# A change to a kernel

A Trainium2 kernel in raw Bass. Each change is traced through the code before it is run; then its result is given, and at the end why.

## The inputs

From the reference program:

~~~python
D_MODEL = 1024
BATCH = 1
SEQ = 256
DEPTH = 2
CHUNK = 64
Q_BLOCK = 128
EPS = 1e-6
N_A_LAYERS = DEPTH // 2
N_B_LAYERS = DEPTH - N_A_LAYERS
A_HEADS = 6
A_HEAD_DIM = 128
A_WIDTH = A_HEADS * A_HEAD_DIM
CONV_K = 4
B_HEADS = 6
QK_NOPE = 128
QK_ROPE = 64
V_HEAD = 128
Q_LORA = 256
KV_LORA = 256
B_WIDTH = B_HEADS * V_HEAD
ROPE_THETA = 10000.0
N_MEM = 256
MEM_HEADS = 4
MEM_HEAD_DIM = 64
MEM_WIDTH = MEM_HEADS * MEM_HEAD_DIM
D_FF = 2816
MIX_WIDTH = A_WIDTH + MEM_WIDTH
A_IN = 4 * A_WIDTH + 2 * A_HEADS + MEM_WIDTH
B_IN = Q_LORA + MEM_WIDTH
DEPTH_2 = 1
SSM_EXPAND = 2
SSM_D_INNER = SSM_EXPAND * D_MODEL
SSM_HEAD_DIM = 64
SSM_HEADS = SSM_D_INNER // SSM_HEAD_DIM
SSM_GROUPS = 8
SSM_HEADS_PER_GROUP = SSM_HEADS // SSM_GROUPS
SSM_STATE = 128
SSM_CONV = 4
SSM_CHUNK = 128
SSM_CONV_DIM = SSM_D_INNER + 2 * SSM_GROUPS * SSM_STATE
ATT_HEADS = 8
ATT_HEAD_DIM = 128
ATT_WIDTH = ATT_HEADS * ATT_HEAD_DIM
MOBA_BLOCK = 256
MOBA_TOPK = 3
N_BRANCHES = 2
LN_EPS = 1e-5
def setup_inputs(seed=0):
    out = dict(first_inputs(seed))
    for name, value in second_inputs(seed + 1).items():
        if name != "x":
            out[name + "_2"] = value
    for name, value in third_inputs(seed + 2).items():
        if name != "x":
            out[name + "_3"] = value
    return out
def setup_inputs(seed=0):
    import zlib
    import numpy as np
    out = dict(_drawn_inputs(seed))
    spreads = {}
    factors = {'mem_norm': 7.171,
     'b_q_norm': 6.995,
     'kv_in_norm': 4.39,
     'kv_lat_norm': 4.418,
     'ffn_norm_3': 6.903,
     'mix_norm_3': 22.776,
     'b_scale_3': 3.243}
    for name, (base, spread) in spreads.items():
        noise = np.random.default_rng([zlib.crc32(name.encode()), seed]).standard_normal(out[name].shape)
        drawn = base * np.exp(spread * noise) if base else spread * noise
        out[name] = __import__('jax').numpy.asarray(drawn.astype(out[name].dtype))
    for name, factor in factors.items():
        out[name] = (out[name] * factor).astype(out[name].dtype)
    return out
~~~

## The kernel

This version passes the check below. Parts that the changes do not touch are left out, as marked.

~~~python
from contextlib import ExitStack, contextmanager
import numpy as np
import concourse.bass as bass
from concourse import mybir
F32 = mybir.dt.float32
F32R = mybir.dt.float32r
I32 = mybir.dt.int32
ALU = mybir.AluOpType
ACT = mybir.ActivationFunctionType
AX_X = mybir.AxisListType.X
P = 128
D = 1024
# ... lines 13 to 20 left out
LEAD = 3
# ... lines 22 to 24 left out
NH = 6
DK = 128
MEM = 256
MH, MD = 4, 64
ROPE = 64
LAT = 256
GRP = 8
HPG = 4
SH = GRP * HPG
# ... lines 34 to 79 left out
    def up(self, by=1):
        self.sent += by
        return self.sem, by
class Core:
    def __init__(self, nc, ctx, A):
        self.nc, self.ctx, self.A = nc, ctx, A
# ... lines 86 to 95 left out
        self.acc = ctx.enter_context(nc.psum_tensor("acc", [P, 4, 512], F32))
# ... lines 97 to 100 left out
        self.params = self.sb("params", [P, 4 * P])
        self.head_rows = self.sb("ssm_rows", [P, 3, SH])
        self.landed = [self.lasting(f"weights_landed_{s}") for s in range(SLOTS)]
        self.rounded = ctx.enter_context(nc.semaphore("weights_rounded"))
        self.split = ctx.enter_context(nc.semaphore("weights_split"))
# ... lines 106 to 109 left out
        self.turned, self.fed_hi, self.fed = (self.lasting("input_" + s) for s in ("turned", "rounded", "split"))
# ... lines 111 to 126 left out
    def c(self, name):
        a, b = CONSTS[name]
        return self.const[:, a:b]
    def count_of(self, name):
        if name not in self.semaphores:
            self.semaphores[name] = Count(self.ctx.enter_context(self.nc.semaphore(name)))
        return self.semaphores[name]
# ... lines 134 to 152 left out
    def rows(self, w, r0, kc):
# ... lines 154 to 159 left out
        _, kc, cols, _ = self.items[n]
        return self.raw[:, n % SLOTS, 0:kc * cols]
    def item(self, n):
        _, kc, cols, _ = self.items[n]
        return [w[:, n % SLOTS, 0:kc * cols].rearrange("p (k n) -> p k n", k=kc) for w in (self.wh, self.wl)]
    def load_weights(self, sp, upto=None):
        while self.issued < min(len(self.items), self.taken + SLOTS if upto is None else upto):
# ... lines 167 to 171 left out
            for cols, src in parts:
                sp.dma_start(self.raw_item(n).rearrange("p (k n) -> p k n", k=kc)[:, :, cols], src).then_inc(*landed.up(16))
            self.landing.append(landed.sent)
            self.issued += 1
    def round_weights(self, act, upto):
        upto = min(upto, self.taken + LEAD)
        while self.n_rounded < min(len(self.items), upto):
            n = self.n_rounded
            _, kc, cols, gain = self.items[n]
            raw, hi = self.raw_item(n), self.item(n)[0]
            act.wait_ge(self.landed[n % SLOTS].sem, self.landing[n])
            if gain is None:
                last = self.nc.scalar.activation(self.wh[:, n % SLOTS, 0:kc * cols], raw, ACT.Copy)
            else:
                g = self.g[gain[0]]
                for k in range(kc):
                    last = self.nc.scalar.activation(hi[:, k, :], raw[:, k * cols:(k + 1) * cols], ACT.Copy,
                                                     scale=g[:, gain[1] + k:gain[1] + k + 1])
            last.then_inc(self.rounded, 1)
            self.n_rounded += 1
# ... lines 192 to 211 left out
    def project(self, pe, n, out, pair, before=None):
# ... lines 213 to 287 left out
    def last_rows(self, pe, n, pairs, tail, before):
# ... lines 289 to 299 left out
        if tail.early:
            tail.feed.turn(pe, 0)
        before(5)
        self.quarter(pe, n, pairs[0], order[3], False, False).then_inc(self.used, 1)
        if tail.early:
            tail.feed.turn(pe, 1)
# ... lines 306 to 323 left out
class Feed:
    def __init__(self, K, src, order, gain=None, norm=False, row=False):
        self.K, self.src, self.order, self.gain, self.norm, self.row = K, src, order, gain, norm, row
        self.turns_left = 4
    def begin(self, ready, late=False):
        K = self.K
        self.late = late
        self.ready = ready
        self.n, K.feeds = K.feeds, K.feeds + 1
# ... lines 333 to 339 left out
    def turn(self, pe, i):
        K = self.K
        t, half = self.order[i]
        pe.wait_ge(*self.ready(i))
        if i >= 2:
            pe.wait_ge(*K.fed(4 * self.n + i - 1))
        for c in range(4):
            at = half * 512 + c * P
            last = K.nc.tensor.transpose(self.bank(i)[:, c * P:(c + 1) * P], self.src[:, t, at:at + P], K.c("ident"))
        last.then_inc(*K.turned.up())
        self.turns_left -= 1
    def round_quarter(self, act, i):
        K, nc = self.K, self.K.nc
        t, half = self.order[i]
        act.wait_ge(*K.turned(4 * self.n + i + 1))
# ... lines 355 to 365 left out
        K, nc = self.K, self.K.nc
# ... lines 367 to 379 left out
    def square_rows(self, act):
        K, nc = self.K, self.K.nc
        if self.norm:
            for t in range(NT):
# ... lines 384 to 386 left out
                nc.scalar.activation(junk, self.src[:, t, :], ACT.Square, accum_out=K.root[:, t:t + 1])\
# ... lines 388 to 391 left out
    def invert_root(self, dve):
        K, nc = self.K, self.K.nc
# ... lines 394 to 398 left out
        if self.row:
            nc.vector.tensor_tensor(K.diag[:, :, :], K.c("ident").unsqueeze(1).to_broadcast([P, NT, P]),
# ... lines 401 to 407 left out
        K = self.K
# ... lines 409 to 412 left out
        K = self.K
# ... lines 414 to 421 left out
    def before_chunk(self, pe, k):
        if k == 0:
            while self.turns_left > (0 if self.late else 1):
                self.turn(pe, 4 - self.turns_left)
        if k == 2 and self.turns_left:
            self.turn(pe, 3)
# ... lines 428 to 430 left out
    def scalar_part(self, act):
        pass
    def vector_part(self, dve):
        pass
class FeedTail:
    early = True
    def __init__(self, K, feed):
        self.K, self.feed, self.order = K, feed, feed.order
    def begin(self):
        K = self.K
# ... lines 441 to 443 left out
    def reserve(self, e):
        pass
    def sync_part(self, sp):
        pass
    def scalar_part(self, act):
        K, feed = self.K, self.feed
# ... lines 450 to 457 left out
        K, feed = self.K, self.feed
# ... lines 459 to 469 left out
class NormTail:
    early = False
    order = BY_TOKENS
    def __init__(self, K, feed, gain, bias=None, first_tokens=False):
        self.K, self.feed, self.rows = K, feed, [v for v in (gain, bias) if v is not None]
# ... lines 475 to 478 left out
        K = self.K
# ... lines 480 to 484 left out
    def sync_part(self, sp):
        K = self.K
# ... lines 487 to 489 left out
        for i, row in enumerate(self.rows):
# ... lines 491 to 493 left out
        K, nc, feed = self.K, self.K.nc, self.feed
# ... lines 495 to 506 left out
    def vector_part(self, dve, last_item, alpha, scale_of):
        K, nc, feed = self.K, self.K.nc, self.feed
# ... lines 509 to 513 left out
        def norm(t):
# ... lines 515 to 523 left out
            if t == 0:
                dve.wait_ge(*K.rows_loaded(self.loaded_at + 16 * len(self.rows)))
# ... lines 526 to 558 left out
class Input:
    def __init__(self, K, src, chunks=DC, pair=None):
        self.K, self.src, self.chunks = K, src, chunks
        self.hi, self.lo = pair or (K.hi, K.lo)
        self.before = 0
        self.rounded, self.split = K.count_of("source_rounded"), K.count_of("source_split")
    def round_chunk(self, act, c):
        if c == 0:
            self.before = self.rounded.sent
        self.K.nc.scalar.activation(self.hi[:, c % DC, :], self.src[:, c, :], ACT.Copy).then_inc(*self.rounded.up())
    def split_chunk(self, dve, c):
        dve.wait_ge(*self.rounded(self.before + c + 1))
        self.K.nc.vector.tensor_tensor(self.lo[:, c % DC, :], self.src[:, c, :], self.hi[:, c % DC, :].bitcast(F32),
# ... lines 572 to 580 left out
    def sum_row(self, pe):
        pass
    def copy_row(self, act):
        pass
    def await_row(self, dve):
        pass
def plan_ffn(K, gate, up, g0, u0, down, gain, between=None):
    for s in range(NF):
# ... lines 589 to 592 left out
        if s:
            K.rows(down, (s - 1) * FSTEP, 2)
    K.rows(down, (NF - 1) * FSTEP, 2)
def plan_rows(K, w):
    for r in range(0, w.shape[0], 2 * P):
        K.rows(w, r, 2)
def plan_columns(K, w, c0, n, gain=None):
    for c in range(c0, c0 + n, FSTEP):
        K.columns(w, c, min(FSTEP, c0 + n - c), w.shape[0] // P, gain)
# ... lines 602 to 615 stand in the diff
        groups.append((names, v.rearrange("n (c p) -> (n c) p", p=P)))
    K.g, pieces, at = {}, [], 0
    for names, v in groups:
        n = v.shape[0]
        for i, name in enumerate(names):
            K.g[name] = K.params[:, at + i * n // len(names):at + (i + 1) * n // len(names)]
        done = 0
        while done < n:
            k = min(n - done, P - (at + done) % P)
            pieces.append(((at + done) // P, (at + done) % P, k, v[done:done + k, :]))
# ... lines 626 to 637 stand in the diff
            for t in range(NT):
                sp.dma_start(K.x[:, t, :], A["x"][0, t * P:(t + 1) * P, :]).then_inc(*x_loaded[t].up(16))
            K.load_weights(sp)
            sp.dma_start(K.const[:, split_at:], A["consts"][:, split_at:]).then_inc(*K.constants_loaded.up(16))
            for i, row in enumerate((A["a_log_2"], A["dt_bias_2"], A["d_skip_2"])):
                sp.dma_start(K.head_rows[:, i, :], row.rearrange("(a h) -> a h", a=1).to_broadcast([P, SH]))\
                    .then_inc(*K.constants_loaded.up(16))
# ... lines 645 to 652 stand in the diff
            K.round_weights(act, 2)
            feed.square_rows(act)
            K.round_weights(act, LEAD)
# ... lines 656 to 673 stand in the diff
            K.split_weights(dve, LEAD)
def rms_norm(K, src, dst, gain, chunks=DC, squares=None):
    nc = K.nc
    squared, summed, rooted, inverse, normed = (K.count_of("norm_" + s) for s in
                                                ("squared", "summed", "rooted", "inverse", "normed"))
    sq = K.h if squares is None else squares
    with ExitStack() as e, K.stage() as (block, _):
# ... lines 681 to 685 left out
        def _(act):
            for c in range(0, chunks, 2):
                nc.scalar.activation(sq[:, c:c + 2, :], src[:, c:c + 2, :], ACT.Square).then_inc(*squared.up())
# ... lines 689 to 698 left out
        def _(dve):
# ... lines 700 to 702 left out
            for c in range(chunks):
                nc.vector.scalar_tensor_tensor(out=dst[:, c, :], in0=src[:, c, :], scalar=gain[:, c:c + 1],
                                               in1=wide_root[:, 1, :], op0=ALU.mult, op1=ALU.mult).then_inc(*normed.up())
def ffn(K, feed, tail, alpha=1.0, join=True, keys=None, gain_row=None):
    nc, norm = K.nc, feed.norm
    gated, gscaled, silued, hidden, hrounded, hsplit = (K.count_of(s) for s in (
# ... lines 709 to 711 left out
    with ExitStack() as e:
# ... lines 713 to 716 left out
        if gain_row is not None:
            grow = e.enter_context(K.fresh("residual_gain", [P, D], F32))
            gain_loaded, renormed = K.count_of("inputs_loaded"), K.count_of("norm_normed")
        with K.stage(3 * NF + early + late, join=join) as (block, n0):
# ... lines 721 to 736 left out
            def _(pe):
# ... lines 738 to 753 left out
                for s in range(NF):
                    before = feed.before_chunk if s == 0 else None
                    K.arrived(pe, a_item(s))
                    if s >= 2:
                        pe.wait_ge(*(gscaled if norm else silued)(s - 1))
# ... lines 759 to 784 left out
            def _(act):
                feed.copy_row(act)
                for s in range(NF):
# ... lines 788 to 799 left out
                    nc.scalar.activation(sg[:, s % 2, :, :], gr[:, s % 2, :, :] if norm else two(gate_bank(s)), ACT.Silu)\
                        .then_inc(*silued.up())
# ... lines 802 to 822 left out
            def _(dve):
                for s in range(NF):
# ... lines 825 to 830 left out
                    if norm:
                        dve.wait_ge(*gated(s + 1))
                        if s >= 2:
                            dve.wait_ge(*silued(s - 1))
# ... lines 835 to 838 left out
                    dve.wait_ge(*silued(s + 1))
# ... lines 840 to 867 left out
def project_out(K, src, chunks, tail, alpha=1.0, inp=None):
    nc, passed = K.nc, inp
    inp = inp or Input(K, src, chunks=chunks)
    items = chunks // 2
    with ExitStack() as e, K.stage(items, join=passed is not None) as (block, n0):
# ... lines 873 to 916 left out
def project_features(K, src, chunks, dst, pair=None):
    nc = K.nc
    added = K.count_of("output_added")
    inp = Input(K, src, chunks=chunks, pair=pair)
# ... lines 921 to 956 left out
    with K.stage(join=True) as (block, _):
# ... lines 958 to 963 left out
def attend(K, heads, terms, v_of, out_of, scale, mask=None, width=P):
    nc = K.nc
    scored, scaled, maxed, negated, exped, inverse, normed, turned, turned_copied, mixed, copied = (
        K.count_of("attention_" + s) for s in ("scored", "scaled", "maxed", "negated", "exped", "inverse",
                                             "normed", "turned", "turned_copied", "mixed", "copied"))
    with ExitStack() as e:
# ... lines 970 to 973 left out
        rows = lambda h: slice(64 * (h % 2), 64 * (h % 2) + 64) if width == 64 else slice(0, P)
        with K.stage() as (block, _):
# ... lines 976 to 979 left out
            def _(pe):
# ... lines 981 to 991 left out
                for h in range(heads + 1):
                    if h + 2 < heads:
                        scores(h + 2)
                    if h < heads:
# ... lines 996 to 998 left out
                        for t in range(NT):
                            for kt in range(NT):
                                last = nc.tensor.transpose(K.work[:, 2 + h % 2, kt * T + t * P:kt * T + (t + 1) * P],
                                                           p_[:, h % 2, t, kt * P:(kt + 1) * P], K.c("ident"))
                        last.then_inc(*turned.up())
                    if h >= 1:
                        g = h - 1
                        pe.wait_ge(*turned_copied(g + 1))
                        if g >= 2:
                            pe.wait_ge(*copied(g - 1))
                        for kt in range(NT):
                            last = nc.tensor.matmul(K.acc[rows(g), g % 2, 0:T], v_of(g, kt), pT[:, g % 2, kt, :],
# ... lines 1011 to 1013 left out
            def _(dve):
                for h in range(heads + 3):
# ... lines 1016 to 1040 left out
                    if h >= 3:
                        g = h - 3
                        dve.wait_ge(*mixed(g + 1))
                        nc.vector.tensor_copy(out_of(g), K.acc[rows(g), g % 2, 0:T]).then_inc(*copied.up())
            @block.scalar
            def _(act):
                for h in range(heads + 1):
                    if h < heads:
                        act.wait_ge(*negated(h + 1))
                        if h >= 2:
                            act.wait_ge(*turned(h - 1))
# ... lines 1052 to 1055 left out
                    if h >= 1:
                        g = h - 1
                        act.wait_ge(*turned(g + 1))
# ... lines 1059 to 1062 left out
def group_norm(K, src, groups, per, scale_width, floor, combine, scratch, squares):
# ... lines 1064 to 1066 left out
    pairs, columns = groups // 2, groups * NT
    with ExitStack() as e:
        sq, diag = squares, scratch
        col = e.enter_context(K.fresh("norm_columns", [P, 2, columns], F32))
        bank = lambda g: K.work[:, g % 4, :].rearrange("p (a t) -> p a t", a=2)
        steps = len(combine(0, bank(0)))
        with K.stage() as (block, _):
# ... lines 1074 to 1077 left out
            def _(act):
                for g in range(pairs):
                    if g >= 2:
                        act.wait_ge(*summed(g - 1))
                    nc.scalar.activation(sq[:, g % 2, :, :], src[:, 2 * g * per:2 * (g + 1) * per, :], ACT.Square)\
                        .then_inc(*squared.up())
                act.wait_ge(*averaged(1))
                nc.scalar.activation(col[:, 0, :], col[:, 0, :], ACT.Sqrt).then_inc(*rooted.up())
# ... lines 1086 to 1103 left out
            def _(dve):
                def make_diagonals(g):
                    if g >= 2:
                        dve.wait_ge(*rowed(g - 1))
                    nc.vector.tensor_tensor(
                        diag[:, g % 2, :, :], K.c("ident").unsqueeze(1).to_broadcast([P, 2 * NT, P]),
                        col[:, 1, 2 * NT * g:2 * NT * (g + 1)].unsqueeze(2).to_broadcast([P, 2 * NT, P]), ALU.mult)\
                        .then_inc(*spread.up())
                dve.wait_ge(*summed(pairs))
                nc.vector.scalar_tensor_tensor(out=col[:, 0, :], in0=K.acc[:, 0, 0:columns], scalar=1.0 / scale_width, in1=floor,
                                               op0=ALU.mult, op1=ALU.add).then_inc(*averaged.up())
                dve.wait_ge(*rooted(1))
                nc.vector.reciprocal(col[:, 1, :], col[:, 0, :]).then_inc(*inverse.up())
# ... lines 1117 to 1125 left out
def delta_mixer(K, feed):
    nc, A = K.nc, K.A
    N = NH * NT
    with ExitStack() as e:
# ... lines 1130 to 1154 left out
        def row(col):
            return col.unsqueeze(2).to_broadcast([P, N, P])
# ... lines 1157 to 1160 left out
        zeroed, first_tap, tap, silued = (K.count_of("conv_" + s) for s in ("zeroed", "raw_ready", "tap_added", "silued"))
        loaded, emptied = K.count_of("inputs_loaded"), K.count_of("projection_scaled")
# ... lines 1163 to 1168 left out
        turned, copied = K.count_of("transposed"), K.count_of("copied")
        prod = products
        with K.stage(11, join=True) as (block, n0):
            bank = lambda i: K.work[:, i % 3, :]
            two = lambda b: b.rearrange("p (m t) -> p m t", m=2)
            rstd = lambda rows, m: K.rstd[0:rows, 0:T].unsqueeze(1).to_broadcast([rows, m, T])
# ... lines 1175 to 1179 left out
            def _(pe):
# ... lines 1181 to 1192 left out
                def turn(j):
                    if j:
                        pe.wait_ge(*copied(j))
                    src = qkv[:, NH:2 * NH, :] if j < 3 else qkv[:, 2 * NH:3 * NH, :]
                    for i in range(4):
                        hh, t = 2 * (j % 3) + i // 2, i % 2
                        last = nc.tensor.transpose(K.acc[:, 3, i * P:(i + 1) * P], src[:, hh, t * P:(t + 1) * P], K.c("ident"))
                    last.then_inc(*turned.up())
# ... lines 1201 to 1215 left out
                for t in range(NT):
                    last = nc.tensor.transpose(K.work[:, 3, 2 * NH * t:2 * NH * (t + 1)], baT[:, 0, t * P:(t + 1) * P],
                                               K.c("ident")[0:2 * NH, 0:2 * NH])
# ... lines 1219 to 1222 left out
                pe.wait_ge(*inputs(1))
                sum_lengths(0)
                item(5)
                sum_lengths(1)
# ... lines 1227 to 1233 stand in the diff
                pe.wait_ge(*spread(1))
# ... lines 1235 to 1245 stand in the diff
                sum_lengths(4)
                item(9)
                sum_lengths(5)
                item(10)
                pe.wait_ge(*masked_once(1))
                pe.wait_ge(*spread(2))
                spread_rows(K.c("ident"))
                pe.wait_ge(*silued(9))
                turn(3)
                pe.wait_ge(*emptied(11))
                multiply(K.work, qT)
                turn(4)
                turn(5)
            @block.scalar
            def _(act):
                def weigh_first_tap(c):
                    if c >= 2:
                        act.wait_ge(*silued(c - 1))
                    act.wait_ge(*emptied(c + 2))
                    for m in range(2):
                        last = nc.scalar.activation(total[:, c % 2, m, :], pad[:, c % 2, m, 0:T], ACT.Copy,
                                                    scale=taps[0][:, chunk(c) + m:chunk(c) + m + 1])
                    last.then_inc(*first_tap.up())
                def silu(c):
                    act.wait_ge(*tap(6 * (c + 1)))
                    nc.scalar.activation(qkv[:, chunk(c):chunk(c) + 2, :], total[:, c % 2, :, :], ACT.Silu).then_inc(*silued.up())
                    if c < 6:
                        act.wait_ge(*silued(c + 1))
# ... lines 1274 to 1276 left out
                def take(j):
                    act.wait_ge(*turned(j + 1))
                    if j < 3:
                        nc.scalar.activation(ktok[:, 4 * j:4 * j + 4, :].rearrange("p n d -> p (n d)"), K.acc[:, 3, :], ACT.Copy)\
                            .then_inc(*copied.up())
                    else:
                        for i in range(4):
                            n = 4 * (j - 3) + i
                            last = nc.scalar.activation(vtok[:, n, :], K.acc[:, 3, i * P:(i + 1) * P], ACT.Copy, scale=beta[:, n:n + 1])
                        last.then_inc(*copied.up())
                act.dma_start(al[:, 0, :], A["a_A_log"][0:1, :].to_broadcast([P, NH])).then_inc(*loaded.up(16))
                act.dma_start(al[:, 1, :], A["a_dt_bias"][0:1, :].to_broadcast([P, NH])).then_inc(*loaded.up(16))
                K.round_weights(act, n0 + LEAD)
# ... lines 1290 to 1300 stand in the diff
                    if c == 1:
                        act.wait_ge(*inputs(1))
                        nc.scalar.activation(h_t(beta), ba[:, :, 0:NH].rearrange("p t h -> p h t"), ACT.Exp, scale=-1.0)
                        nc.scalar.activation(al[:, 0, :], al[:, 0, :], ACT.Exp)
                        nc.scalar.activation(e_, e_, ACT.Exp).then_inc(*exped.up())
# ... lines 1306 to 1438 left out
        with K.stage() as (block, _):
# ... lines 1440 to 1443 left out
            def _(pe):
                def multiply_first(q):
# ... lines 1446 to 1452 left out
                    for j in range(4):
                        n = 4 * (q % G) + j
                        last = nc.tensor.matmul(first_bank(q)[:, j * P:(j + 1) * P], CT[:, n, :],
                                                K.c("ident") if q < G else X[:, n, :], start=True, stop=True)
# ... lines 1457 to 1472 left out
            def _(dve):
# ... lines 1474 to 1476 left out
                ident = K.c("ident").unsqueeze(1).to_broadcast([P, 4, P])
# ... lines 1478 to 1480 left out
                for q in range(STEPS):
                    r = parts(q)
                    if q < G:
                        dve.wait_ge(*first(q + 1))
                        nc.vector.tensor_tensor(X[:, r, :], ident, four(first_bank(q)), ALU.subtract).then_inc(*updated.up())
                        nc.vector.tensor_tensor(XT[:, r, :], ident, CT[:, r, :], ALU.subtract).then_inc(*updated.up())
# ... lines 1487 to 1537 left out
        with K.stage(3) as (block, n0):
# ... lines 1539 to 1553 left out
            def six(bank0, hh, rows=slice(0, P)):
                return K.work[rows, bank0 + hh // 4, (hh % 4) * P:(hh % 4 + 1) * P]
            def flat(bank0, rows=slice(0, P)):
                return K.work[rows, bank0:bank0 + 2, :].rearrange("p b i -> p (b i)")[:, 0:NH * P]\
# ... lines 1558 to 1634 left out
class MemoryKeys:
    early, late = 0, 4
    def __init__(self, K, e):
        self.K = K
        sb = lambda name, shape, dt=F32: e.enter_context(K.fresh(name, shape, dt))
        self.mem, self.col = sb("mem_tokens", [P, NT, D]), sb("mem_columns", [P, 3, NT])
        self.hi, self.lo = sb("mem_hi", [P, DC, T], F32R), sb("mem_lo", [P, DC, T], F32R)
        self.loaded, self.passed, self.turned = (K.count_of(s) for s in ("inputs_loaded", "projection_passed_on", "transposed"))
# ... lines 1643 to 1654 stand in the diff
            for c in range(4):
                at = half * 512 + c * P
                last = K.nc.tensor.transpose(K.acc[:, j, c * P:(c + 1) * P], self.mem[:, t, at:at + P], K.c("ident"))
            last.then_inc(*self.turned.up())
    def expand(self, pe, n):
        K, nc = self.K, self.K.nc
# ... lines 1661 to 1674 left out
    def prepare(self, act):
        K, nc, col = self.K, self.K.nc, self.col
        act.wait_ge(*self.loaded(16))
        for t in range(NT):
            nc.scalar.activation(self.lo[:, 4 * t:4 * t + 4, :].rearrange("p c i -> p (c i)"), self.mem[:, t, :], ACT.Square,
                                 accum_out=col[:, 0, t:t + 1]).then_inc(*self.squared.up())
        act.wait_ge(*self.squared(NT))
# ... lines 1682 to 1688 stand in the diff
        for t in range(NT):
            nc.vector.tensor_scalar(self.mem[:, t, :], self.mem[:, t, :], col[:, 2, t:t + 1], None, ALU.mult)\
                .then_inc(*self.normed.up())
    def square(self, act):
# ... lines 1693 to 1701 stand in the diff
                                              scale=K.g["mem_norm"][:, at:at + 1])
# ... lines 1703 to 1708 stand in the diff
            for c in range(4):
                at = 4 * half + c
                last = K.nc.vector.scalar_tensor_tensor(
                    out=self.lo[:, at, t * P:(t + 1) * P], in0=K.acc[:, j, c * P:(c + 1) * P],
# ... lines 1713 to 1716 left out
        K, nc = self.K, self.K.nc
# ... lines 1718 to 1722 left out
    def sines(self, act):
        pass
    def angles(self, dve):
        pass
    def tables(self, dve):
        pass
class LatentKeys:
# ... lines 1730 to 1733 left out
    def __init__(self, K, e):
        self.K = K
        sb = lambda name, shape, dt=F32: e.enter_context(K.fresh(name, shape, dt))
        K.k_nope, K.k_rope = sb("k_nope", [P, NH, T]), sb("k_rope", [ROPE, 1, T])
        K.v_mla = sb("v_mla", [P, NT, NH * P])
        K.cos, K.sin = sb("cos", [ROPE, T]), sb("sin", [ROPE, T])
# ... lines 1740 to 1742 left out
        self.loaded, self.scaled, self.passed = (K.count_of(s) for s in (
            "inputs_loaded", "projection_scaled", "projection_passed_on"))
# ... lines 1745 to 1751 left out
        K = self.K
# ... lines 1753 to 1755 left out
        K = self.K
# ... lines 1757 to 1761 left out
        K, nc = self.K, self.K.nc
# ... lines 1763 to 1785 left out
    def prepare(self, act):
        pass
# ... lines 1788 to 1791 left out
        K, nc = self.K, self.K.nc
# ... lines 1793 to 1799 left out
        K, nc = self.K, self.K.nc
# ... lines 1801 to 1814 left out
        K, nc = self.K, self.K.nc
# ... lines 1816 to 1821 left out
        K, nc = self.K, self.K.nc
# ... lines 1823 to 1833 left out
        K, nc, ang, k = self.K, self.K.nc, self.ang, self.turns
# ... lines 1835 to 1852 left out
        K, nc = self.K, self.K.nc
# ... lines 1854 to 1858 left out
def latent_mixer(K, feed, tail):
    nc = K.nc
    HEADS, W = MH + NH, P + ROPE
    with ExitStack() as e:
# ... lines 1863 to 1868 left out
        scored, scaled, maxed, negated, exped, inverse, normed, turned, taken, mixed, rounded, split = (
            K.count_of("attention_" + s) for s in (
                "scored", "scaled", "maxed", "negated", "exped", "inverse", "normed", "turned", "turned_copied", "mixed",
# ... lines 1872 to 1879 left out
        rows = lambda h: slice(64 * (h % 2), 64 * (h % 2) + 64) if h < MH else slice(0, P)
        chunk = lambda h: h // 2 if h < MH else h - MH + 2
        scale = lambda h: MD ** -0.5 if h < MH else W ** -0.5
        with K.stage(8, join=True) as (block, n0):
# ... lines 1884 to 1892 left out
            def _(pe):
                def scores(h):
                    if h >= 2:
                        pe.wait_ge(*scaled(h - 1))
                    for t in range(NT):
                        if h < MH:
                            ts = tokens[t][0]
                            last = nc.tensor.matmul(K.work[:, h % 2, t * T:(t + 1) * T], qm[rows(h), h // 2, ts],
                                                    K.mem_k[rows(h), 1, h // 2, :], start=True, stop=True)
# ... lines 1902 to 1908 left out
                def turn(h):
                    pe.wait_ge(*normed(2 * h + 2))
                    if h:
                        pe.wait_ge(*taken(h))
                    if h < MH:
                        for t in range(NT):
                            for kt in range(NT):
                                last = nc.tensor.transpose(K.work[:, 2, kt * T + t * P:kt * T + (t + 1) * P],
                                                           p_[:, h % 2, t, kt * P:(kt + 1) * P], K.c("ident"))
                    else:
                        for at in range(3):
                            last = nc.tensor.transpose(K.work[:, 2, at * P:(at + 1) * P], flat(p_, h)[:, at * P:(at + 1) * P],
                                                       K.c("ident"))
                    last.then_inc(*turned.up())
                def mix(h):
# ... lines 1924 to 1926 left out
                    for kt in range(NT):
                        if h < MH:
                            last = nc.tensor.matmul(K.work[rows(h), 3, 0:T], K.mem_v[:, 1, kt, h * MD:(h + 1) * MD], pT[:, h % 2, kt, :],
# ... lines 1930 to 1977 left out
                turn(0)
                expand(1)
                scores(3)
                turn(1)
# ... lines 1982 to 1985 left out
                turn(2)
# ... lines 1987 to 1992 left out
                turn(3)
# ... lines 1994 to 1996 left out
                for h in range(MH, HEADS):
# ... lines 1998 to 2007 left out
                    turn(h)
# ... lines 2009 to 2017 left out
            def _(act):
                def exps(h):
                    act.wait_ge(*negated(h + 1))
                    if h >= 2:
                        act.wait_ge(*turned(h - 1))
# ... lines 2023 to 2026 left out
                def take(h):
                    act.wait_ge(*turned(h + 1))
# ... lines 2029 to 2032 left out
                def attended(h):
                    act.wait_ge(*mixed(h + 1))
                    nc.scalar.activation(K.hi[rows(h), chunk(h), :], K.work[rows(h), 3, 0:T], ACT.Copy).then_inc(*rounded.up())
# ... lines 2036 to 2081 left out
            def _(dve):
# ... lines 2083 to 2109 left out
                def attended(h):
                    dve.wait_ge(*rounded(h + 1))
                    nc.vector.tensor_tensor(K.lo[rows(h), chunk(h), :], K.work[rows(h), 3, 0:T],
                                            K.hi[rows(h), chunk(h), :].bitcast(F32), ALU.subtract).then_inc(*split.up())
# ... lines 2114 to 2173 left out
def hybrid_attention(K, feed, dtT):
    nc, bg = K.nc, K.g["b_gate"]
    with ExitStack() as e:
# ... lines 2177 to 2182 left out
        valued, passed, scored, scaled, maxed, negated, exped, inverse, normed, turned, taken, mixed, rounded, split, opened, gated = (
            K.count_of("attention_" + s) for s in (
                "values", "projected", "scored", "scaled", "maxed", "negated", "exped", "inverse", "normed", "turned",
                "turned_copied", "mixed", "attended_rounded", "attended_split", "gate_opened", "gated"))
        with K.stage(21, join=True) as (block, n0):
# ... lines 2188 to 2195 left out
            def _(pe):
# ... lines 2197 to 2212 left out
                def turn(h):
                    pe.wait_ge(*normed(2 * h + 2))
                    if h >= 2:
                        pe.wait_ge(*taken(h - 1))
                    for at in range(3):
                        last = nc.tensor.transpose(K.acc[:, 2 + h % 2, at * P:(at + 1) * P], flat(p_, h)[:, at * P:(at + 1) * P],
                                                   K.c("ident"))
                    last.then_inc(*turned.up())
# ... lines 2221 to 2266 left out
            def _(act):
# ... lines 2268 to 2270 left out
                def copy_turned(h):
                    act.wait_ge(*turned(h + 1))
# ... lines 2273 to 2291 left out
                for hs in range(8):
# ... lines 2293 to 2296 left out
                    if hs >= 2:
                        act.wait_ge(*turned(hs - 1))
# ... lines 2299 to 2366 left out
def hybrid_conv(K, xbc, xdt, btok, zt, dtT, dt, dt2, dskip, before):
# ... lines 2368 to 2371 left out
    opened, zeroed, raw, tap, silued, vec, exps, small, summed, turned, copied = (K.count_of("conv_" + s) for s in (
# ... lines 2373 to 2375 left out
    with ExitStack() as e:
        pad = e.enter_context(K.fresh("conv_pad", [P, 2, 2, 3 + T], F32))
        summed_taps = e.enter_context(K.fresh("conv_sum", [P, 2, 2, T], F32))
        with K.stage(ITEMS + 2, join=True) as (block, n0):
# ... lines 2380 to 2383 left out
            def _(pe):
                def turn(i):
                    pe.wait_ge(*silued(i + 1))
                    if i >= 3:
                        pe.wait_ge(*copied(i - 2))
                    for t in range(1 if i < 4 else NT):
                        for m in range(2):
                            last = nc.tensor.transpose(K.acc[:, 1 + i % 3, t * T + m * P:t * T + (m + 1) * P],
                                                       xbc[:, 2 * pair_of(i) + m, t * P:(t + 1) * P], K.c("ident"))
                    last.then_inc(*turned.up())
# ... lines 2394 to 2411 left out
            def _(act):
                def silu(i):
                    act.wait_ge(*tap(6 * i + 6))
                    c = 2 * pair_of(i)
                    nc.scalar.activation(xbc[:, c:c + 2, :], summed_taps[:, i % 2, :, :], ACT.Silu).then_inc(*silued.up())
                act.wait_ge(*before)
                K.round_weights(act, n0 + LEAD)
                for i in range(ITEMS):
                    act.wait_ge(K.used, n0 + i + 1)
                    if i >= 2:
                        act.wait_ge(*silued(i - 1))
# ... lines 2423 to 2449 left out
            def _(dve):
                def take(i):
                    dve.wait_ge(*turned(i + 1))
# ... lines 2453 to 2461 left out
                    last.then_inc(*copied.up())
# ... lines 2463 to 2465 left out
                for i in range(ITEMS):
                    K.split_weights(dve, n0 + i + 1 + LEAD)
                    dve.wait_ge(*raw(i + 1))
                    if i >= 2:
                        dve.wait_ge(*silued(i - 1))
# ... lines 2471 to 2531 left out
def hybrid_gates(K, xbc, xlo, zt, before, tail):
    nc, bg = K.nc, K.g["b_gate"]
    silued, gated, squared, summed, rooted, inverse, spread, rowed, normed, rounded, split, opened, mixed, added, hi_ready, lo_ready = (
# ... lines 2535 to 2537 left out
    with ExitStack() as e:
# ... lines 2539 to 2541 left out
        diag, col = sb("y_diagonals", [P, 2, 2 * NT, P]), sb("y_columns", [P, 2, GRP * NT])
        tmp = zt[:, :, :, :].rearrange("p b m t -> p b (m t)")
        with K.stage(18, join=True) as (block, n0):
# ... lines 2545 to 2553 left out
            def _(pe):
# ... lines 2555 to 2563 left out
                def rows(r):
# ... lines 2565 to 2570 left out
                for i in range(2, 12):
                    if i >= 4:
                        pe.wait_ge(*(silued(i - 3) if i < 10 else opened(2 * (i - 9))))
# ... lines 2574 to 2599 left out
            def _(act):
# ... lines 2601 to 2609 left out
                for i in range(8):
                    if i >= 2:
# ... lines 2612 to 2614 left out
                        nc.scalar.activation(zt[:, i % 2, :, :], K.work[:, i % 2, :].rearrange("p (m t) -> p m t", m=2), ACT.Silu)\
                            .then_inc(*silued.up())
# ... lines 2617 to 2642 left out
            def _(dve):
# ... lines 2644 to 2650 left out
                def inverted(half):
                    dve.wait_ge(*rooted(half + 1))
                    cols = slice(4 * NT * half, 4 * NT * (half + 1))
                    nc.vector.reciprocal(col[:, 1, cols], col[:, 0, cols]).then_inc(*inverse.up())
# ... lines 2655 to 2669 left out
                for i in range(8):
# ... lines 2671 to 2676 left out
                    if i >= 2:
                        dve.wait_ge(*silued(i - 1))
# ... lines 2679 to 2705 left out
def state_space(K, xbc, xdt, btok, dt2, dskip, before):
    nc = K.nc
    da, acum, edec = dt2[:, 0, :], dt2[:, 1, :], dt2[:, 3, :]
    with ExitStack() as e:
# ... lines 2710 to 2721 left out
        with K.stage(join=True) as (block, _):
# ... lines 2723 to 2820 left out
            def _(act):
                def spread(q):
# ... lines 2823 to 2825 left out
                    col = da[:, t * SH + HPG * g:t * SH + HPG * (g + 1)]
# ... lines 2827 to 2848 left out
        before = hybrid_attention(K, x_in, dtT)
# ... lines 2850 to 2857 left out
        before = hybrid_conv(K, xbc, xdt, btok, zt, dtT, dt, dt2, dskip, before)
        before = state_space(K, xbc, xdt, btok, dt2, dskip, before)
# ... lines 2860 to 2862 left out
        project_out(K, None, DC, tail, alpha=ALPHA, inp=passed)
def gating_mixer(K, feed, tail):
    nc, A = K.nc, K.A
    with ExitStack() as e:
# ... lines 2867 to 2872 left out
        loaded, turned, masked, step, rooted, spread, mixed, gated, multiplied, activated = (K.count_of(s) for s in (
# ... lines 2874 to 2877 left out
        with K.stage(24, join=True) as (block, n0):
# ... lines 2879 to 2892 left out
            def _(pe):
# ... lines 2894 to 2929 left out
                for i in range(8):
# ... lines 2931 to 2933 left out
                    if i == 4:
                        pe.wait_ge(*loaded(32))
                        for b in range(2):
                            for j in range(4):
                                last = nc.tensor.transpose(K.acc[:, 2 + b, j * P:(j + 1) * P], ws[:, 4 * b + j, :], K.c("ident"))
                            last.then_inc(*turned.up())
# ... lines 2940 to 2983 left out
            def _(dve):
                def mask_weights():
                    for b in range(2):
                        dve.wait_ge(*turned(b + 1))
# ... lines 2988 to 3050 left out
def pool_mixer(K, feed, tail):
    nc = K.nc
    PAD, scale = 16, K.g["pool_scale"]
    with ExitStack() as e:
# ... lines 3055 to 3058 left out
        cleared, step, ready = (K.count_of(s) for s in ("copied", "pool_step", "pool_ready"))
        scaled, rounded, split = (K.count_of(s) for s in ("projection_scaled", "source_rounded", "source_split"))
        y_rounded, y_split = K.count_of("attention_attended_rounded"), K.count_of("attention_attended_split")
        with K.stage(12, join=True) as (block, n0):
# ... lines 3063 to 3117 left out
            def _(dve):
                K.split_weights(dve, n0 + LEAD)
                for m in (a, b, c):
                    nc.vector.memset(m[:, :, 0:PAD], 0.0).then_inc(*cleared.up())
                feed.await_row(dve)
                dve.wait_ge(*cleared(3))
                for j in range(4):
# ... lines 3125 to 3131 left out
                    src = a
                    for n in range(g + 1):
# ... lines 3134 to 3137 left out
                        src = dst
# ... lines 3139 to 3162 left out
        K = Core(nc, ctx, A)
        memory = ctx.enter_context(ExitStack())
        K.mem_k = memory.enter_context(K.fresh("mem_keys", [P, 2, 2, MEM], F32))
        K.mem_v = memory.enter_context(K.fresh("mem_values", [P, 2, NT, MH * MD], F32))
# ... lines 3167 to 3250 left out
        ffn(K, plain[0], tails[0], alpha=ALPHA, gain_row=A["final_norm"])
# ... lines 3252 to 3275 left out
    arrays, A = {}, {}
# ... lines 3277 to 3279 left out
        A[name] = nc.dram_tensor(f"in_{name}", a.shape, mybir.dt.from_np(a.dtype), kind="ExternalInput").ap()
# ... lines 3281 to 3284 left out
~~~

## The check

Each version is built for the chip and then run in the instruction-level simulator with its race detector on. The run must end, and the outputs must be finite and agree with the reference within bounds. A version can fail by a data race, a semaphore race, a deadlock, NaN or inf, wrong values, a read of memory that it has not written, or a refusal by the build. The simulator fills memory that was never written with NaN and refuses most reads of bytes that still belong to an earlier tile.

## Change 1, to the kernel above

~~~diff
--- before.py
+++ after.py
@@ -602,14 +602,17 @@
 def start(K, feed):
     nc, A = K.nc, K.A
     rows = K.ctx2.enter_context(K.fresh("vector_rows", [P, 4, P], F32))
+    K.vector_rows = rows
     cleared, turned, copied = (K.count_of(s) for s in ("rows_cleared", "transposed", "copied"))
     first_constants, vectors_loaded = K.count_of("identity_loaded"), K.count_of("vectors_loaded")
+    first_vectors = K.count_of("inputs_loaded")
     x_loaded = [K.count_of(f"x_tile_{t}_loaded") for t in range(NT)]
     vectors = [("mem_norm", A["mem_norm"]), ("kv_in", A["kv_in_norm"]), ("kvlat", A["kv_lat_norm"]), ("bq", A["b_q_norm"][0]),
                ("aout", A["a_out_norm"][0]), ("conv_b", A["conv_b_2"]), ("ssm_norm", A["ssm_norm_w_2"]),
                ("b_gate", A["b_gate_2"]), ("final", A["final_norm"]), ("v_gain", A["a_v_norm_3"][0]), ("pool_scale", A["b_scale_3"][0])]
-    groups = [([name], v.rearrange("(c p) -> c p", p=P)) for name, v in vectors]
-    for names, v in ((["ffn1_0", "ffn1_1"], A["ffn1_norm"]), (["mix_0", "mix_1"], A["mix_norm"]),
+    groups = [(["ffn1_0", "ffn1_1"], A["ffn1_norm"].rearrange("n (c p) -> (n c) p", p=P))]
+    groups += [([name], v.rearrange("(c p) -> c p", p=P)) for name, v in vectors]
+    for names, v in ((["mix_0", "mix_1"], A["mix_norm"]),
                      (["ffn2_0", "ffn2_1"], A["ffn2_norm"]), (["mix3_0", "mix3_1"], A["mix_norm_3"]),
                      (["ffn3_00", "ffn3_01", "ffn3_10", "ffn3_11"], A["ffn_norm_3"].rearrange("a b d -> (a b) d")),
                      ([f"conv_a{k}" for k in range(4)], A["a_conv"][0]), ([f"conv_s{k}" for k in range(4)], A["conv_w_2"])):
@@ -626,12 +629,17 @@
             done += k
         at += n
     assert at <= 4 * P
+    _, _, urgent, urgent_src = pieces.pop(0)
+    K.first_params = urgent
     split_at = CONSTS["tri64"][0]
     with K.stage(join=True) as (block, _):
         feed.begin(lambda i: x_loaded[feed.order[i][0]](16))
         @block.gpsimd
         def _(pool):
             nc.gpsimd.memset(rows[:, :, :], 0.0).then_inc(*cleared.up())
+            pool.wait_ge(*cleared(1))
+            for tile, p, k, src in pieces:
+                nc.gpsimd.dma_start(rows[p:p + k, tile, :], src).then_inc(*vectors_loaded.up(16))
         @block.sync
         def _(sp):
             sp.dma_start(K.const[:, 0:split_at], A["consts"][:, 0:split_at]).then_inc(*first_constants.up(16))
@@ -645,8 +653,7 @@
         @block.scalar
         def _(act):
             act.wait_ge(*cleared(1))
-            for tile, p, k, src in pieces:
-                act.dma_start(rows[p:p + k, tile, :], src).then_inc(*vectors_loaded.up(16))
+            act.dma_start(rows[0:urgent, 0, :], urgent_src).then_inc(*first_vectors.up(16))
             for i in range(4):
                 feed.round_quarter(act, i)
             act.wait_ge(*copied(1))
@@ -656,18 +663,16 @@
         @block.tensor
         def _(pe):
             pe.wait_ge(*first_constants(16))
+            pe.wait_ge(*first_vectors(16))
+            nc.tensor.transpose(K.acc[:, 0, 0:urgent], rows[0:urgent, 0, :], K.c("ident")[0:urgent, 0:urgent]).then_inc(*turned.up())
             for i in range(4):
                 feed.turn(pe, i)
-            pe.wait_ge(*vectors_loaded(16 * len(pieces)))
-            for tile in range(4):
-                last = nc.tensor.transpose(K.acc[:, 0, tile * P:(tile + 1) * P], rows[:, tile, :], K.c("ident"))
-            last.then_inc(*turned.up())
         @block.vector
         def _(dve):
+            dve.wait_ge(*turned(1))
+            nc.vector.tensor_copy(K.params[:, 0:urgent], K.acc[:, 0, 0:urgent]).then_inc(*copied.up())
             for i in range(4):
                 feed.split_quarter(dve, i)
-            dve.wait_ge(*turned(1))
-            nc.vector.tensor_copy(K.params[:, :], K.acc[:, 0, :]).then_inc(*copied.up())
             dve.wait_ge(*copied(1))
             K.split_weights(dve, 2)
             feed.invert_root(dve)
@@ -1227,7 +1232,7 @@
                 pe.wait_ge(*decay(1))
                 nc.tensor.matmul(K.work[:, 3, 0:N], K.c("tri64"), g, start=True, stop=True)
                 nc.tensor.matmul(K.work[:, 3, N:2 * N], K.c("same64"), g, start=True, stop=True).then_inc(*summed.up())
-                pe.wait_ge(*silued(3))
+                pe.wait_ge(*silued(1))
                 turn(0)
                 item(6)
                 feed.await_row(pe)
@@ -1235,11 +1240,13 @@
                 spread_rows(K.c("tri64"))
                 pe.wait_ge(*cumulated(1))
                 sum_lengths(2)
+                pe.wait_ge(*silued(2))
                 turn(1)
                 item(7)
+                pe.wait_ge(*silued(3))
+                turn(2)
                 pe.wait_ge(*rooted(1))
                 sum_lengths(3)
-                turn(2)
                 item(8)
                 pe.wait_ge(*decayed(1))
                 multiply(K.acc, kT)
@@ -1290,11 +1297,12 @@
                 feed.copy_row(act)
                 K.round_weights(act, n0 + 1 + LEAD)
                 for c in range(9):
-                    weigh_first_tap(c)
-                    K.round_weights(act, n0 + c + 2 + LEAD)
                     if c == 6:
                         act.wait_ge(*lengths(3))
                         nc.scalar.activation(rk, K.work[:, 3, 2 * N:3 * N], ACT.Sqrt, bias=K.c("epsilon")[:, 0:1]).then_inc(*rooted.up())
+                    K.round_weights(act, n0 + c + 2 + LEAD)
+                    weigh_first_tap(c)
+                    if c == 6:
                         take(1)
                     if c:
                         silu(c - 1)
@@ -1643,12 +1651,18 @@
         self.squared, self.rooted, self.inverse, self.normed = (
             K.count_of("norm_" + s) for s in ("squared", "rooted", "inverse", "normed"))
         self.rounded, self.split = K.count_of("source_rounded"), K.count_of("source_split")
+        self.vectors_loaded, self.vectors_copied = K.count_of("vectors_loaded"), K.count_of("copied")
     def sync_part(self, sp):
         sp.dma_start(self.mem[:, :, :], self.K.A["mem"][0].rearrange("(t p) d -> p t d", p=P)).then_inc(*self.loaded.up(16))
     def project(self, pe, n):
-        pass
+        K = self.K
+        pe.wait_ge(*self.vectors_loaded(0))
+        for tile in range(4):
+            last = K.nc.tensor.transpose(K.acc[:, 1, tile * P:(tile + 1) * P], K.vector_rows[:, tile, :], K.c("ident"))
+        last.then_inc(*self.turned.up())
     def sum_squares(self, pe):
         K = self.K
+        pe.wait_ge(*self.vectors_copied(1))
         for j in range(4):
             t, half = j // 2, j % 2
             pe.wait_ge(*self.normed(t + 1))
@@ -1682,7 +1696,9 @@
         nc.scalar.activation(col[:, 1, :], col[:, 0, :], ACT.Sqrt, bias=K.c("epsilon")[:, 0:1], scale=1.0 / D)\
             .then_inc(*self.rooted.up())
     def scale(self, dve):
-        nc, col = self.K.nc, self.col
+        K, nc, col = self.K, self.K.nc, self.col
+        dve.wait_ge(*self.turned(1))
+        nc.vector.tensor_copy(K.params[:, K.first_params:], K.acc[:, 1, K.first_params:]).then_inc(*self.vectors_copied.up())
         dve.wait_ge(*self.rooted(1))
         nc.vector.reciprocal(col[:, 2, :], col[:, 1, :]).then_inc(*self.inverse.up())
         dve.wait_ge(*self.inverse(1))
@@ -1693,9 +1709,10 @@
         pass
     def root_and_round(self, act):
         K = self.K
+        act.wait_ge(*self.vectors_copied(1))
         for j in range(4):
             t, half = j // 2, j % 2
-            act.wait_ge(*self.turned(j + 1))
+            act.wait_ge(*self.turned(j + 2))
             for c in range(4):
                 at = 4 * half + c
                 last = K.nc.scalar.activation(self.hi[:, at, t * P:(t + 1) * P], K.acc[:, j, c * P:(c + 1) * P], ACT.Copy,
@@ -1703,6 +1720,7 @@
             last.then_inc(*self.rounded.up())
     def normalise(self, dve):
         K = self.K
+        dve.wait_ge(*self.vectors_copied(1))
         for j in range(4):
             t, half = j // 2, j % 2
             dve.wait_ge(*self.rounded(j + 1))
~~~

### Trace

1. The hunks, in order.
 - `start`, set-up: `vector_rows` is kept as `K.vector_rows`. Count `inputs_loaded` gets the alias `first_vectors`. The `ffn1` gains become the first group.
 - `start`, queues: `pieces.pop(0)` becomes the urgent piece. The remaining row loads move from the scalar queue to gpsimd.
 - `start`, scalar, tensor, vector: one small load, one small transpose into `K.acc` bank 0 and one small copy to `K.params` now come first.
 - `delta_mixer`, tensor: `turn(0)`, `turn(1)`, `turn(2)` wait for 1, 2 and 3 silus, and `turn(2)` precedes the `rooted` wait.
 - `delta_mixer`, scalar: at c=6 the square root precedes `round_weights` and `weigh_first_tap`.
 - `MemoryKeys`: `project` transposes all four row tiles into `K.acc` bank 1. `scale` copies them to `K.params`. Waits on `copied` are added and the `transposed` target moves from j+1 to j+2.

2. Is the popped piece really both ffn1 gains? `ffn1_norm` has DEPTH=2 rows of 1024, so `(n c) p` gives 16 rows of 128. The first piece has at=0, done=0 and k=min(16, 128)=16: tile 0, partitions 0 to 15. `urgent` is 16. `K.g["ffn1_0"]` is columns 0:8 and `ffn1_1` is 8:16. The same `groups` list assigns the offsets of all other names, so they move consistently. The group is whole.

3. Shapes of the small transpose: input `rows[0:16, 0, :]` is 16 by 128, the identity is 16 by 16, and the output `K.acc[:, 0, 0:16]` is 128 by 16. All are F32, the source in SBUF and the output in PSUM. VectorE then copies PSUM to SBUF at F32. The operands are legal. The identity is covered by `first_constants(16)`.

4. Writers of `rows`: the gpsimd memset increments `cleared`. The scalar queue waits `cleared(1)` before its DMA, and gpsimd waits for it before its DMAs. Their row ranges are disjoint. The tensor engine waits `first_vectors(16)` before the urgent read. These accesses are ordered if that wait can be met only by the urgent load.

5. Can anything else meet `first_vectors(16)`? The count is `inputs_loaded`, and `MemoryKeys.sync_part` also increments it from the sync queue. `ffn` has `join=True` by default, which may let the sync engine run on from `start` into its stage. If the memory load were issued there with nothing before it, its 16 could satisfy the tensor engine's wait. The bodies of `stage` and of the ffn sync block are left out. So are any waits on weight slots in front of `sync_part`, and those waits would depend on the split weights, hence on `copied(1)`. The point stays open as a possible semaphore race, not a shown one. In the other direction, `self.loaded(16)` must still mean the memory load; that holds if a count is relative to its stage, as step 6 examines.

6. Does `vectors_loaded(0)` wait for anything? The same `Count` objects are used in many stages with targets that restart at 1: `copied(1)` in `start`, `copied(j)` in `delta_mixer`, `mixed(g + 1)` in `attend` and `mixed(h + 1)` in `latent_mixer`. Targets are therefore counted from a base taken per stage. With increments that are not reset across joined stages, target 0 in the later stage is the base, 16 times the number of remaining pieces. That is the complete set of gpsimd loads, since `start` issued them all. The class body of `Count` is left out, so this is inferred from use. The Trainium skill says only the full increments of a DMA mean its data has landed, and the full sum asks for that.

7. `project` reads every partition of the four row tiles. Unused rows were zeroed by the memset, ordered before the gpsimd DMAs through `cleared(1)`. Rows 0 to 15 of tile 0 were awaited earlier on the same tensor queue. No unwritten byte is met, provided `K.ctx2` still holds `vector_rows`; its closing is left out.

8. Banks: `project` writes `K.acc` bank 1. `start` used bank 0 for the small transpose, so the two do not touch one bank. `scale` waits `turned(1)`, copies columns 16:512 from bank 1 and raises `copied`. `sum_squares` waits `vectors_copied(1)` before its transposes into banks 0 to 3. The earlier VectorE copy from bank 0 precedes the bank 1 copy on VectorE, and its own increment is part of that stage's base. Both reuses are ordered.

9. Counts on `transposed`: `project` raises it to 1 and `sum_squares` then to 2, 3, 4, 5. `root_and_round` waits j+2, that is 2 to 5. The four line up if `project` is called once. The caller is left out; its `n` argument suggests a first item number.

10. Readers of `K.params` beyond column 16: `root_and_round` uses `K.g["mem_norm"]` after `vectors_copied(1)`. The ffn1 gains used by `round_weights` come from the small copy, which the scalar queue awaits by `copied(1)` in `start`. Later gains follow `root_and_round` on the scalar queue unless weights of a later stage are rounded before it; that placement is left out.

11. Cycle in `MemoryKeys`: VectorE's `scale` now needs `project`, which needs only loads. `sum_squares` then needs VectorE's copy and `normed`, both in `scale`. ScalarE waits for VectorE's copy. No printed edge goes back.

12. `delta_mixer`, the key turns: `turn(j)` for j below 3 reads key heads 2j and 2j+1. Previously `silued(3)` sufficed for all three, so the first three chunks are the keys. If `chunk` takes the pairs in ascending order, `silued(1)`, `(2)`, `(3)` cover heads 0-1, 2-3 and 4-5. `chunk` is left out.

13. Does `turn(2)` ahead of `rooted` hang? It waits `copied(2)`, from `take(1)` at c=6 on ScalarE. Ahead of that stand `lengths(3)`, the square root, `round_weights` and `weigh_first_tap(6)`, which waits `emptied(8)`. The tensor engine has issued `sum_lengths(0)`, `(1)`, `(2)`, `turn(1)` and `item(7)`, the eighth item, before `turn(2)`. `take(1)` needs `turned(2)`, also issued. The wait closes without `sum_lengths(3)`.

14. Can the earlier square root hang or collide? At c=6 it needs `lengths(3)`, given by `sum_lengths(2)`, before `item(7)`. Weights for item 7 were requested at c=5 with `n0 + 10` as the limit. The root reads `K.work` bank 3, which the tensor engine does not write again until after `rooted(1)`. Reads of that bank by VectorE up to `cumulated(1)` precede `sum_lengths(2)`. Later VectorE reads of it are left out.

15. Weighing: operands, counts, banks and both reordered queues close on the printed lines. The riskiest new access is the tensor read of the urgent rows behind the shared `inputs_loaded` count. It is closed by `pe.wait_ge(*first_vectors(16))` if the memory load cannot come first, which step 5 leaves open. Next is `vectors_loaded(0)`, sound under per-stage bases. No fault certain on every schedule was found. The forecast is a pass, with a semaphore race as the main alternative.

Verdict before the run: it passes the check (chance of passing: 58 in 100).

### Result

The version failed with a semaphore race.

~~~text
SemaphoreRace: SP (I-191) increments semaphore 131:inputs_loaded from 16 to 32 and is not ordered after PE (I-133)'s wait for it >= 16, which can be met by Activation (I-96) (incremented it to 16) and also by this update: on hardware the wait may pass after either.
~~~

## Trying a fix

Step 5 of the trace already found this fault and left it open: PE (I-133) is the wait `first_vectors(16)`, Activation (I-96) the urgent row load, and SP (I-191) most likely the memory load, taking `inputs_loaded` from 16 to 32. With no semaphore to spare, `identity_loaded` can count both early loads.

~~~diff
--- before.py
+++ after.py
@@ -606,5 +606,5 @@
     cleared, turned, copied = (K.count_of(s) for s in ("rows_cleared", "transposed", "copied"))
     first_constants, vectors_loaded = K.count_of("identity_loaded"), K.count_of("vectors_loaded")
-    first_vectors = K.count_of("inputs_loaded")
+    first_vectors = first_constants
     x_loaded = [K.count_of(f"x_tile_{t}_loaded") for t in range(NT)]
     vectors = [("mem_norm", A["mem_norm"]), ("kv_in", A["kv_in_norm"]), ("kvlat", A["kv_lat_norm"]), ("bq", A["b_q_norm"][0]),
@@ -663,6 +663,5 @@
         @block.tensor
         def _(pe):
-            pe.wait_ge(*first_constants(16))
-            pe.wait_ge(*first_vectors(16))
+            pe.wait_ge(*first_vectors(32))
             nc.tensor.transpose(K.acc[:, 0, 0:urgent], rows[0:urgent, 0, :], K.c("ident")[0:urgent, 0:urgent]).then_inc(*turned.up())
             for i in range(4):
~~~

The identity load and the urgent load raise `identity_loaded` by 16 each, and the single wait for 32 needs both in full, so their order does not matter. The wait for 16 is gone, since either load could have met it. `inputs_loaded` again starts with the memory load, and no semaphore is added. The risks are a use of `identity_loaded` in left-out lines and a second fault hidden by this race; a pass is likelier. Chance of passing: 80 in 100.

The patched version passed the check.

The run confirms that one wait for 32 removes the race and that no second fault shows in the simulator; the patched version was not run on a chip. The patch cures the fault and gives up nothing, as the transpose needed both loads anyway. "With no semaphore to spare" rests on no printed line. That SP (I-191) is the memory load is inferred from `sync_part`; the message names only the queue and the semaphore.

## Why change 1 failed

A wait for at least a count of DMA increments is sound only if every increment it did not count comes after the wait, or after the increments it did count. The urgent load broke this by sharing a count that `sync_part` also raises. Before the change, no printed line of `start` used `inputs_loaded`; the row loads used `vectors_loaded`.

A chip could be harmed: the Trainium skill's DMA page says two DMAs in flight on one semaphore can fill a count before the first has landed. The transpose could then read rows still zero, giving wrong ffn1 gains (not run). How often SP gets that far ahead is unknown.

The trace in hindsight. Step 5 asked the right question and named the sync queue's memory load, but left it "open as a possible semaphore race". Step 15 then forecast a pass and listed the wait itself as closing the risk "if the memory load cannot come first", a condition never shown.

The printed code leaned the other way. `ffn` has `join=True` by default, `sync_part` shows no wait before its `dma_start`, and no printed SP line waits on the tensor engine's use of the rows. A possible slot wait was given as an unseen protector. The exact place of `sync_part` in the ffn stage is left out.

Step 4 tied the ordering of the urgent read to the same condition. It is true as worded, but the condition does not hold, so the read is not ordered. Step 7 leans on the same wait without the condition: "Rows 0 to 15 of tile 0 were awaited earlier" is false as a proof that they had landed, since the memory load can help to meet that wait. Step 15's "counts" therefore do not close on the printed lines.

Step 6's reading of `vectors_loaded(0)` as a base of the earlier loads is consistent with the patched version, which keeps that line and passes. The recounted numbers of steps 2, 9 and 13 stand. Step 14 is late about item 7: the argument `n0 + c + 2 + LEAD` is `n0 + 10` at c=5, but it already covers item 7 at c=3 as `n0 + 8`; its conclusion does not change.

To carry over. When a load is given an existing semaphore by name, list every other increment of that name, on any queue, in the same or a joined later stage. Each one that the wait does not count must be ordered after the wait or after the increments that it counts; otherwise the target must need them all.
